# A change to a kernel

A Trainium2 kernel in raw Bass for eight cores. Each change is traced through the code before it is run; then its result is given, and at the end why.

## The inputs

From the reference program:

~~~python
D_MODEL = 1024
BATCH = 8
SEQ = 4096
DEPTH = 1
CHUNK = 64
SUB = 16
N_SUB = CHUNK // SUB
HG_DK = 128
HG_HEADS = D_MODEL // HG_DK
HG_DV = D_MODEL // HG_HEADS
HG_WIDTH = HG_HEADS * HG_DK
HG_VWIDTH = HG_HEADS * HG_DV
CONV_WIDTH = D_MODEL
CONV_TAPS = 31
FFN_HIDDEN = -(-8 * D_MODEL // (3 * 256)) * 256
DEEPNORM_ALPHA = (2 * DEPTH) ** 0.25
DEEPNORM_BETA = (8 * DEPTH) ** -0.25
LN_EPS = 1e-5
IN_WIDTH = 2 * HG_WIDTH + 2 * HG_VWIDTH + 2 * CONV_WIDTH + 2 * D_MODEL
IN_SPLITS = [HG_WIDTH,
             2 * HG_WIDTH,
             2 * HG_WIDTH + HG_VWIDTH,
             2 * HG_WIDTH + 2 * HG_VWIDTH,
             2 * HG_WIDTH + 2 * HG_VWIDTH + CONV_WIDTH,
             2 * HG_WIDTH + 2 * HG_VWIDTH + 2 * CONV_WIDTH,
             2 * HG_WIDTH + 2 * HG_VWIDTH + 2 * CONV_WIDTH + D_MODEL]
kernel_name = "hgrn2_conformer_conv_gated_hybrid"
def setup_inputs(seed: int = 0) -> dict:
    key = jax.random.key(seed)
    ks = jax.random.split(key, 20)
    f32 = jnp.float32
    def nrm(k, shape, scale):
        return jax.random.normal(k, shape, f32) * scale
    return {
        "x": jax.random.normal(ks[0], (BATCH, SEQ, D_MODEL), f32),
        "w_in": nrm(ks[1], (DEPTH, D_MODEL, IN_WIDTH), D_MODEL ** -0.5),
        "lb_param": nrm(ks[2], (DEPTH + 1, HG_WIDTH), 0.1),
        "hg_norm_g": 1.0 + nrm(ks[3], (DEPTH, HG_DV), 0.01),
        "w_hg_out": nrm(ks[4], (DEPTH, HG_VWIDTH, D_MODEL), HG_VWIDTH ** -0.5),
        "conv_w": nrm(ks[5], (DEPTH, CONV_TAPS, CONV_WIDTH), CONV_TAPS ** -0.5),
        "conv_b": nrm(ks[6], (DEPTH, CONV_WIDTH), 0.01),
        "conv_ln_g": 1.0 + nrm(ks[7], (DEPTH, CONV_WIDTH), 0.01),
        "conv_ln_b": nrm(ks[8], (DEPTH, CONV_WIDTH), 0.01),
        "w_conv_out": nrm(ks[9], (DEPTH, CONV_WIDTH, D_MODEL), CONV_WIDTH ** -0.5),
        "w_out": nrm(ks[10], (DEPTH, D_MODEL, D_MODEL), D_MODEL ** -0.5 * DEEPNORM_BETA),
        "ln1_g": 1.0 + nrm(ks[11], (DEPTH, D_MODEL), 0.01),
        "ln1_b": nrm(ks[12], (DEPTH, D_MODEL), 0.01),
        "w_ffn_in": nrm(ks[13], (DEPTH, D_MODEL, 2 * FFN_HIDDEN), D_MODEL ** -0.5),
        "w_ffn_out": nrm(ks[14], (DEPTH, FFN_HIDDEN, D_MODEL), FFN_HIDDEN ** -0.5 * DEEPNORM_BETA),
        "ln2_g": 1.0 + nrm(ks[15], (DEPTH, D_MODEL), 0.01),
        "ln2_b": nrm(ks[16], (DEPTH, D_MODEL), 0.01),
    }
~~~

## The kernel

This version passes the check below. Parts that the changes do not touch are left out, as marked.

~~~python
import itertools
import numpy as np
from contextlib import ExitStack
import concourse.bass as bass
import concourse.mybir as mybir
from concourse.bass_utils import run_bass_kernel_spmd
F32 = mybir.dt.float32
BF16 = mybir.dt.bfloat16
AF = mybir.ActivationFunctionType
ALU = mybir.AluOpType
D = 1024
NH = 8
FFN = 2816
NFF = FFN // 128
TAPS = 31
ALPHA = 2.0 ** 0.25
LN_EPS = 1e-5
RMS_EPS = LN_EPS * 128.0
N_CORES = 8
SEQ = 4096
TS = 512
TW = 158
CG = 16
UW = 33
PAGE = 128
XLAT = 0.1
OVERLAP = {"act": 0.09, "dve": 0.085, "pool": 0.05}
DMA_LAT = {"sp": 2.4, "pool": 4.4}
DMA_SHARE = {"sp": 0.37, "pool": 0.63}
STATS = False
CBIAS = 0
CLEAD = 4
TAILM = 4
MA = 0
TAILN = 1
TBIAS = 0
NW1 = 12
NWARM = 40
NW2 = 27
NCAST = 23
PP_N = 48
CST_N = 132
TAB_N = 128 * 1266
class Queues:
    def __init__(self):
        self.now = 0.0
        self.left = {"sp": [], "pool": []}
    @staticmethod
    def rates(left):
        both = bool(left["sp"]) and bool(left["pool"])
        return {q: (DMA_SHARE[q] if both else 1.0) for q in left if left[q]}
    def run(self, left, now, until):
        while True:
            r = self.rates(left)
            if not r:
                return max(now, until)
            q = min(r, key=lambda k: left[k][0] / r[k])
            step = left[q][0] / r[q]
            if now + step > until:
# ... lines 60 to 66 left out
    def issue(self, q, t, work):
        if t > self.now:
            self.now = self.run(self.left, self.now, t)
        self.left[q].append(work)
        left = {k: list(v) for k, v in self.left.items()}
        now = self.now
        while left[q]:
            r = self.rates(left)
            step = min(left[k][0] / r[k] for k in r)
            now = self.run(left, now, now + step + 1e-9)
        return now + DMA_LAT[q]
class Prog:
    ENGS = ("pe", "act", "dve", "pool", "sp")
    SAME_SYNC = ("act", "dve", "pool")
    TBL_US = 2.5
    PRIO_US = 0.01
    def __init__(self):
        self.ops = []
        self.lastw = {}
        self.readers = {}
        self.dsem_count = {}
        self.epoch = 0
        self.bias = 0
    def add(self, eng, fn, reads=(), writes=(), dsem=None, dur=0.3, lat=0.0, tbl=None, prio=0, nb=0, alts=None):
        i = len(self.ops)
        deps = set()
        for r in reads:
            w = self.lastw.get(r)
            if w is not None:
                deps.add(w)
        for w_ in writes:
            lw = self.lastw.get(w_)
            if lw is not None:
                deps.add(lw)
            deps.update(self.readers.get(w_, ()))
        deps.discard(i)
        for r in reads:
            self.readers.setdefault(r, {})[i] = None
        for w_ in writes:
            self.lastw[w_] = i
            self.readers[w_] = {}
        op = dict(eng=eng, fn=fn, deps=deps, dsem=dsem, sig=False, dval=None, ep=self.epoch,
                  dur=dur, lat=lat, tbl=tbl, prio=i + prio + self.bias, nb=nb, alts=alts)
        if dsem is not None:
            self.dsem_count[dsem] = self.dsem_count.get(dsem, 0) + 16
            op["dval"] = self.dsem_count[dsem]
        self.ops.append(op)
        return i
    def list_schedule(self):
        ops = self.ops
        n = len(ops)
        body = [i for i in range(n) if ops[i]["fn"] is not None]
        tailops = [i for i in range(n) if ops[i]["fn"] is None]
        succ = [[] for _ in range(n)]
        indeg = [0] * n
        last_d = {}
        for i in body:
            ds = set(ops[i]["deps"])
            k = ops[i]["dsem"]
            if k is not None:
                if k in last_d:
                    ds.add(last_d[k])
# ... lines 129 to 137 left out
        def make_ready(i):
            for e_ in (ops[i]["alts"] or (ops[i]["eng"],)):
                ready[e_].append(i)
# ... lines 141 to 146 left out
        while left:
            best = None
            for e in self.ENGS:
                lst = ready[e]
                if not lst:
                    continue
                t_e = max(eng_free[e], min(ready_t[i] for i in lst))
# ... lines 154 to 157 left out
            if e == "act":
                i = min(lst, key=lambda q: (max(t_e, ready_t[q]) + self.PRIO_US * ops[q]["prio"] +
                                            (self.TBL_US if ops[q]["tbl"] not in (None, tbl_cur) else 0.0)))
                t_e = max(t_e, ready_t[i])
            else:
                i = min((q for q in lst if ready_t[q] <= t_e + 1e-9), key=lambda q: ops[q]["prio"])
            op = ops[i]
            if op["alts"]:
                for e_ in op["alts"]:
                    ready[e_].remove(i)
                op["fn"], op["dur"] = op["alts"][e]
                op["eng"], op["alts"] = e, None
            else:
                lst.remove(i)
            dur = op["dur"]
            if e == "act" and op["tbl"] is not None and op["tbl"] != tbl_cur:
                dur += 1.3
                tbl_cur = op["tbl"]
            eng_free[e] = t_e + dur - (0.0 if op["dsem"] else OVERLAP.get(e, 0.0))
            fin = t_e + dur
            if op["dsem"]:
                fin = queues.issue(e, t_e, op["nb"])
            makespan = max(makespan, fin)
            op["t"], op["fin"] = t_e, fin
            order.append(i)
            left -= 1
            for j in succ[i]:
                indeg[j] -= 1
                lat = (0.03 if e != "pe" else 0.0) if ops[j]["eng"] == e and op["dsem"] is None else XLAT
                if fin + lat > ready_t[j]:
                    ready_t[j] = fin + lat
# ... lines 189 to 197 left out
    def finalize(self):
        ops = self.ops
        for op in ops:
            keep = set()
            for d in op["deps"]:
                dop = ops[d]
                if dop["dsem"] is not None:
                    keep.add(d)
                elif dop["eng"] != op["eng"] or op["eng"] in self.SAME_SYNC:
# ... lines 207 to 210 left out
        for op in ops:
            if op["dsem"] is None and op["sig"]:
                k = (op["eng"], op["ep"])
                cnt[k] = cnt.get(k, 0) + 1
# ... lines 215 to 217 left out
        for op in ops:
            need = {}
            for d in op["deps"]:
                dop = ops[d]
                if dop["dsem"] is not None:
                    key, val = ("d", dop["dsem"]), dop["dval"]
                else:
                    key, val = ("e", (dop["eng"], dop["ep"])), dop["sval"]
# ... lines 226 to 233 left out
            op["waits"] = waits
    def emit(self, block, esems, dsems):
        handles = {"pe": block.tensor, "act": block.scalar, "dve": block.vector,
                   "pool": block.gpsimd, "sp": block.sync}
        for ename in self.ENGS:
            myops = [op for op in self.ops if op["eng"] == ename]
            if not myops:
                continue
            def body(eng, myops=myops, ename=ename):
                for op in myops:
                    for (kind, k), val in op["waits"]:
                        eng.wait_ge(dsems[k] if kind == "d" else esems[k], val)
                    if op["fn"] is None:
                        continue
                    inst = op["fn"](eng)
                    if op["dsem"] is not None:
                        inst.then_inc(dsems[op["dsem"]], 16)
                    elif op["sig"]:
                        inst.then_inc(esems[(ename, op["ep"])], 1)
            handles[ename](body)
class Sbuf:
    def __init__(self, nc):
        self.nc = nc
        self.base = (nc.sbuf_base + PAGE - 1) // PAGE * PAGE
        self.end = 229368
        self.names = {}
        self.n = 0
    def at(self, name, off, shape, dt):
        sz = 4 if dt == F32 else 2
        nb = sz
        for d in shape[1:]:
            nb *= d
        assert self.base + off + nb <= self.end, (name, self.base + off + nb - self.end)
        self.n += 1
        nm = f"sb_{name}_{self.n}"
        h = self.nc.alloc_sbuf_tensor_at(nm, shape, dt, offset=self.base + off)
        self.names[h[:].tensor.name] = off
        return h
def build_nc(S):
    NST = S // TS
    NBLK = S // 128
    nc = bass.Bass("TRN2", target_bir_lowering=False)
    def din(name, shape):
        return nc.dram_tensor(name, shape, F32, kind="ExternalInput").ap()
# ... lines 278 to 287 left out
    out_d = nc.dram_tensor("out", [S, D], F32, kind="ExternalOutput").ap()
    w2b_d = nc.dram_tensor("w2b", [NW2, 128, 4096], BF16).ap()
    tabb_t = nc.dram_tensor("tabb", [128, TAB_N // 128], BF16)
    tabb_d = tabb_t.ap()
    tabb_h = tabb_d.tensor
    ons_d = nc.dram_tensor("ons", [NST, 128, 8, TS], BF16).ap()
    ys_d = nc.dram_tensor("ys", [D, S], F32).ap()
    ys_h = ys_d.tensor
    P = Prog()
    A = Sbuf(nc)
    es = ExitStack()
    with es:
        pos = [0]
        def take(nbytes):
            o = pos[0]
            pos[0] += (nbytes + PAGE - 1) // PAGE * PAGE
            return o
        cst = A.at("cst", take(CST_N * 4), [128, CST_N], F32)
        pp = A.at("pp", take(PP_N * 4), [128, PP_N], F32)
        identB = A.at("identB", take(256), [128, 128], BF16)
        ones128 = A.at("ones128", take(256), [128, 128], BF16)
        ones1024 = A.at("ones1024", take(256), [128, 128], BF16)
# ... lines 310 to 327 left out
        to = take(2 * 5120)
# ... lines 329 to 336 left out
        F = [A.at(f"F{i}", take(4096), [128, 2, TS], F32) for i in range(4)]
# ... lines 338 to 347 left out
        U = [A.at(f"U{p}", take(1536), [128, 6, 128], BF16) for p in range(2)]
# ... lines 349 to 353 left out
        def sub(start, end):
            c = [start]
            def f(name, shape, dt):
                nb = 4 if dt == F32 else 2
                for d in shape[1:]:
                    nb *= d
                h = A.at(name, c[0], shape, dt)
                c[0] += (nb + PAGE - 1) // PAGE * PAGE
                assert c[0] <= end, (name, c[0] - end)
                return h
            return f
# ... lines 365 to 370 left out
        R0 = inR("R0", [128, 4, D], F32)
        hT = inR("hT", [128, 8, TS], BF16)
        part = A.at("part", ro + 8192, [128, 8, TS], F32)
        on0 = A.at("on0", ro + 24576, [128, 8, TS], BF16)
# ... lines 375 to 389 left out
        pst = es.enter_context(nc.psum_tensor("pst", [128, 4096], F32))
        psname = {pst[:].tensor.name}
        NEP = 16
        esems = {(e, ep): es.enter_context(nc.semaphore(f"s_{e}_{ep}"))
                 for e in ("pe", "act", "dve", "pool") for ep in range(NEP)}
        dsems = {}
        def keys(ap):
            nm = ap.tensor.name
            dims = [list(d) for d in ap.ap]
            sz = 4 if ap.dtype == F32 else 2
            row = dims[0][0]
            col = ap.offset % row
            if nm in psname:
                last = col + sum(st_ * (n_ - 1) for st_, n_ in dims[1:])
                return [("ps", b) for b in range(col * sz // 2048, last * sz // 2048 + 1)]
            base = A.names[nm]
            dd = []
            for st_, n_ in dims[1:]:
# ... lines 408 to 424 left out
            return [("sb", q) for q in pg]
        def ks(*aps):
            r = []
            for a in aps:
                if a is not None and not isinstance(a, (int, float)):
                    r += keys(a)
            return r
        def fsz(ap):
            n = 1
            for d in ap.shape[1:]:
                n *= d
            return n
        def mmg(lst, er=(), rk=None, fast=True):
            rd, wr, dur = list(er), [], 0.0
            for (o, l, r, s0, s1) in lst:
                if rk is None:
                    rd += ks(l, r)
                wr += ks(o)
                n_ = fsz(r)
                dur += n_ / 2371.0 if n_ >= 128 else 0.0292
            if rk is not None:
                rd += rk
            def fn(e):
                for (o, l, r, s0, s1) in lst:
                    i = e.matmul(o, lhsT=l, rhs=r, start=s0, stop=s1)
                return i
            P.add("pe", fn, rd, set(wr), dur=dur)
        def trg(lst, ident):
            rd, wr = ks(ident), []
            for (o, i_) in lst:
                rd += ks(i_)
                wr += ks(o)
            def fn(e):
                for (o, i_) in lst:
                    i = e.transpose(o, i_, ident)
                return i
            P.add("pe", fn, rd, set(wr), dur=0.056 * len(lst))
        TB = {AF.Tanh: "A", AF.Silu: "A", AF.Ln: "B", AF.Exp: "B", AF.Sigmoid: "C"}
        def act(out, in_, func, scale=None, bias=None, er=(), ew=(), wkeys=None, prio=0):
            kw = {}
            np_ = 0
            if scale is not None:
                kw["scale"] = scale
                np_ += not isinstance(scale, float)
            if bias is not None:
                kw["bias"] = bias
                np_ += not isinstance(bias, float)
            P.add("act", lambda e: e.activation(out=out, in_=in_, func=func, **kw),
                  ks(in_, scale, bias) + list(er), (ks(out) if wkeys is None else wkeys) + list(ew),
                  dur=0.17 + fsz(out) / 1200.0 + 0.1 * np_, tbl=TB.get(func), prio=prio)
        def fast(*aps):
            return all(a.tensor.name not in psname for a in aps)
        def tt_(out, in0, in1, op, eng="dve", wkeys=None):
            d = 0.17 + fsz(out) / 960.0 if eng == "dve" else 0.2 + fsz(out) / 474.0
            P.add(eng, lambda e: e.tensor_tensor(out=out, in0=in0, in1=in1, op=op), ks(in0, in1),
                  ks(out) if wkeys is None else wkeys, dur=d)
        def ts_(out, in0, s1, s2, op0, op1, eng="dve"):
            d = 0.17 + fsz(out) / (1700.0 if fast(in0, out) else 960.0)
            P.add(eng, lambda e: e.tensor_scalar(out=out, in0=in0, scalar1=s1, scalar2=s2, op0=op0, op1=op1),
                  ks(in0, s1, s2), ks(out), dur=d)
        def stt(out, in0, scalar, in1, op0, op1, wkeys=None, er=()):
            P.add("dve", lambda e: e.scalar_tensor_tensor(out=out, in0=in0, scalar=scalar, in1=in1,
                                                          op0=op0, op1=op1), ks(in0, in1, scalar) + list(er),
                  ks(out) if wkeys is None else wkeys, dur=0.17 + fsz(out) / 960.0)
        def cp_any(out, in_, scale=None):
            kw = {} if scale is None else {"scale": scale}
            if scale is None:
                fv = lambda e: e.tensor_copy(out=out, in_=in_)
            else:
                fv = lambda e: e.tensor_scalar(out=out, in0=in_, scalar1=scale, scalar2=None, op0=ALU.mult, op1=ALU.bypass)
            P.add("act", fv, ks(in_), ks(out),
                  alts={"act": (lambda e: e.activation(out=out, in_=in_, func=AF.Copy, **kw), 0.17 + fsz(out) / 1200.0),
                        "dve": (fv, 0.17 + fsz(out) / 960.0)})
        def shifted(out, in_, bias):
            fa = lambda e: e.activation(out=out, in_=in_, func=AF.Identity, bias=bias)
            P.add("act", fa, ks(in_, bias), ks(out), alts={
                "act": (fa, 0.27 + fsz(out) / 1200.0),
                "dve": (lambda e: e.tensor_scalar(out=out, in0=in_, scalar1=bias, scalar2=None, op0=ALU.add, op1=ALU.bypass),
                        0.17 + fsz(out) / 1700.0)})
        def cp(out, in_, eng="dve"):
            if eng == "act":
                P.add("act", lambda e: e.activation(out=out, in_=in_, func=AF.Copy), ks(in_), ks(out),
                      dur=0.17 + fsz(out) / 1200.0)
            else:
                P.add(eng, lambda e: e.tensor_copy(out=out, in_=in_), ks(in_), ks(out),
                      dur=0.17 + fsz(out) / (1920.0 if eng == "dve" and fast(in_, out) else 960.0))
        def memset(ap, v, eng="pool"):
            P.add(eng, lambda e: e.memset(ap, v), [], ks(ap), dur=0.3 + fsz(ap) / 960.0)
        def dma(eng, out, in_, sem, rd=(), wr=(), nbytes=None, prio=0):
            if sem not in dsems:
                dsems[sem] = es.enter_context(nc.semaphore("d_" + sem))
            r_, w_ = list(rd), list(wr)
            if in_.tensor.name in A.names:
                r_ += ks(in_)
            if out.tensor.name in A.names:
                w_ += ks(out)
            P.add(eng, lambda e: e.dma_start(out=out, in_=in_), r_, w_, dsem=sem,
                  dur=0.45 if eng == "sp" else 0.6, prio=prio, nb=nbytes)
        free = {"h": [0, 2, 4], "c": [6, 7]}
        def newps(pool):
            i = free[pool].pop(0)
            return pst[:, i * 512:(i + (2 if pool == "h" else 1)) * 512]
        def relps(pool, *hs):
            for h in hs:
                free[pool].append(keys(h)[0][1])
        cnt = {}
        def rot(name, lst):
            i = cnt.get(name, 0)
            cnt[name] = i + 1
            return lst[i % len(lst)]
        def xload(t, k, n=4, gate=None):
            w = 8 // n
            dma("pool", xT[:, t, k * w:(k + 1) * w, :], xt_d[t, :, k * w:(k + 1) * w, :], f"x{(t % 2) * 4 + k}",
                rd=[] if gate is None else [gate], nbytes=w * 0.89)
        SLOT1 = {0: 0, 1: 1, 8: 4, 2: 2, 9: 3, 3: 4, 4: 0, 10: 1, 5: 3, 6: 2, 11: 4, 7: 1}
        def w1chunk(b, k, gate=None):
            i = SLOT1[b]
            dma("pool", slots[i][:, 2 * k:2 * k + 2, :].rearrange("p a b -> p (a b)"), w1_d[b, :, k * 1024:(k + 1) * 1024],
                f"w{i}{k}", rd=[] if gate is None else [gate], nbytes=2.9)
        ssem = ([f"v{i}" for i in range(7)] + [f"o{i}_{j}" for i in range(2) for j in range(4)] + ["R0", "R1"] +
                [f"t{i}" for i in range(14)])
        def stage(items, n):
            w = 8 // n
            for k in range(n):
                for dst, src, a, eng in items:
                    st = stg[a][:, k * w:(k + 1) * w, :].rearrange("p a b -> p (a b)")
                    dma("sp", st, src[:, k * w * 512:(k + 1) * w * 512], ssem.pop(0), nbytes=1.03 if w == 1 else w * 0.65)
                    out = dst[:, k * w:(k + 1) * w, :].rearrange("p a b -> p (a b)")
                    cp(out, st, eng)
        memset(ones128[:], 1.0 / 128.0, eng="dve")
        warm = pst[:, 3584:3712]
        mmg([(warm, ones128[:], ones128[:], True, True) for _ in range(NWARM)])
        for kc in range(8):
            dma("sp", stg01[:, kc, :], xw_d[:, kc, :], ssem.pop(0), nbytes=1.4)
            cp(slots[SLOT1[8]][:, kc, :], stg01[:, kc, 512:1024])
            cp(xT[:, 0, kc, :], stg01[:, kc, 0:512], "act")
        dma("sp", cst[:], cst_d, "c0", nbytes=2.75)
        dma("sp", pp[:], pp_d, "c1", nbytes=1.0)
        stage([(slots[SLOT1[0]], w1_d[0], 2, "dve")], 4)
        stage([(slots[SLOT1[1]], w1_d[1], 3, "dve")], 4)
# ... lines 565 to 571 left out
        for i in range(2):
            P.add("dve", lambda e, i=i: e.memset(ub[i][:, :, 0:1, :], 0.0), [],
                  [("u", i, "z")] + (ks(stg[3][:]) if i else []), dur=0.9)
        P.bias = 200
        tt_(lbt[:, 3, :], lbp[:, 0, :], lbp[:, 1, :], ALU.subtract)
# ... lines 577 to 580 left out
        P.bias = 0
        glu_done = [0]
        first = []
        def quad(a):
            return a.rearrange("p (a b) -> p a b", b=4)
        def glu_unit(q, blk):
            if blk == 0 and q > 0:
                w1_flush(8 + q)
            W = slots[SLOT1[8 + q]]
            par = q % 2
            if q == 0 and blk < 4:
                if blk == 0:
                    first.extend([newps("c"), newps("c"), newps("h")])
                    first[2:] = [first[2][:, 0:512], first[2][:, 512:1024]]
                    for kc in range(8):
                        mmg([(first[b], xT[:, 0, kc, b * 128:b * 128 + 128], W[:, kc, :],
                              kc == 0, kc == 7) for b in range(4)])
                ps = first[blk]
                sg = rot("sg", sg1)
                act(sg[:], ps[:, 256:512], AF.Tanh, scale=0.5)
                stt(ub[par][:, :, 1 + blk, :], quad(sg[:]), 1.0, quad(ps[:, 0:256]), ALU.add, ALU.mult, wkeys=[("u", par, blk)])
                if blk < 2:
                    relps("c", ps)
                if blk == 3:
                    relps("h", first[2])
                glu_done[0] = blk + 1
                return
            ps = newps("c")
            mmg([(ps, xT[:, blk // 4, kc, blk % 4 * 128:blk % 4 * 128 + 128], W[:, kc, :], kc == 0, kc == 7) for kc in range(8)])
            sg = rot("sg", sg1)
            act(sg[:], ps[:, 256:512], AF.Tanh, scale=0.5)
            stt(ub[par][:, :, 1 + blk, :], quad(sg[:]), 1.0, quad(ps[:, 0:256]), ALU.add, ALU.mult, wkeys=[("u", par, blk)],
                er=[("u", par, "z")])
            relps("c", ps)
            glu_done[0] = q * NBLK + blk + 1
        def conv_load(q, g):
            G = q * CG + g
            T = Tt[G % 2]
            src = bass.AP(tabb_h, G * CG * TW, [[1, 128], [1, CG * TW]])
            dma("sp", T[:], src, f"T{G % 2}", rd=["tabb"] + ([("u", 0, 20)] if G < 2 else []), nbytes=3.6)
        def conv_unit(q, g):
            G = q * CG + g
            T = Tt[G % 2]
            u = ub[q % 2]
            ps = newps("c")
            lst = []
            for gr in range(4):
                for tail in range(2):
                    for j in range(4):
# ... lines 630 to 633 left out
                        rh = T[:, ti + 128:ti + 158] if tail else T[:, ti:ti + 128]
                        lst.append((o, lh, rh, not tail, bool(tail)))
            mmg(lst, rk=ks(T[:], u[:, g * CG // 4:(g + 1) * CG // 4]) + [("u", q % 2, "z")] +
                [("u", q % 2, b) for b in range(NBLK)])
            P.ops[-1]["dur"] = 0.48
            ys = yst[G % 3]
            if NBLK < 32:
# ... lines 641 to 643 left out
            for r0, n in rows:
                cp_any(ys[r0:r0 + n, :, ::-1], ps[r0:r0 + n].rearrange("p (a b) -> p a b", a=4), scale=0.5)
            for jj, (r0, n) in enumerate(rows):
                dst = bass.AP(ys_h, (G * CG + jj) * S, [[128, n], [4 * S, 4], [1, 128]])
                dma("sp", dst, ys[r0:r0 + n], f"y{G % 3}_{jj}", wr=[("ys", G, jj)], nbytes=1.0)
            relps("c", ps)
            if g + 2 < CG:
                conv_load(q, g + 2)
        def c_thread():
            for q in range(5):
# ... lines 654 to 656 left out
                for k in range(NBLK if q < 4 else CG):
# ... lines 658 to 663 left out
                    yield
        c8 = lambda a: a.rearrange("p (c t) -> p c t", t=64)
        flat = lambda a: a.rearrange("p a t -> p (a t)")
        def rms(s):
            p, t = divmod(s, NST)
            pM = newps("h")
            mmg([(pM[:, h * 512:(h + 1) * 512], ones128[:], osq[:, h, :], True, True) for h in range(2)])
            act(flat(rs1[:]), pM, AF.Ln, bias=c_eps_rms, er=[("ln", s + 1)], ew=[("rms", s)])
            relps("h", pM)
            act(flat(rs1[:]), flat(rs1[:]), AF.Exp, scale=-0.5)
            o_ = onst
            tt_(flat(o_[:]), flat(ot[:]), flat(rs1[:]), ALU.mult, wkeys=ks(o_[:]) + [("step", s)])
            dma("sp", ons_d[t, :, 2 * p:2 * p + 2, :], o_[:], f"os{t}", wr=[("ons", t, p)], nbytes=1.6)
        def pair(s):
            p, t = divmod(s, NST)
# ... lines 679 to 685 left out
            def proj(W, c0):
                ps = newps("h")
                for h in range(2):
                    mmg([(ps[:, h * 512:(h + 1) * 512], W[:, kc, c0 + h * 128:c0 + (h + 1) * 128], xT[:, t, kc, :],
                          kc == 0, kc == 7) for kc in range(8)])
                return ps
            if s == 0:
                pf, pq = newps("h"), newps("h")
                for kq in range(4):
                    mmg([(ps[:, h * 512:(h + 1) * 512], Wqf[:, kc, c0 + h * 128:c0 + (h + 1) * 128], xT[:, t, kc, :],
                          kc == 0, kc == 7) for ps, c0 in ((pf, 256), (pq, 0)) for h in range(2)
                         for kc in (2 * kq, 2 * kq + 1)])
            if live:
                ps = pf if s == 0 else proj(Wqf, 256)
                act(flat(F1[:]), ps, AF.Tanh, scale=0.5)
                relps("h", ps)
                yield
            if live:
                ps = pq if s == 0 else proj(Wqf, 0)
                act(flat(F0[:]), ps, AF.Silu)
                relps("h", ps)
                yield
            if s >= 1:
                pT = newps("h")
                pv = pT[:, 0:512].bitcast(BF16)
                Kf = [K3[:, h].rearrange("p c s t -> p (c s t)") for h in range(2)]
                trg([(pv[:, (h * 4 + b) * 128:(h * 4 + b + 1) * 128], Kf[h][:, b * 256:b * 256 + 128])
                     for h in range(2) for b in range(4)], identB[:])
                cp_any(ktm[:].rearrange("p h a b -> p (h a b)"), pv)
                relps("h", pT)
                pA = newps("h")
                mmg([(pA[:, h * 512 + b * 128 + hf * 64:h * 512 + b * 128 + hf * 64 + 64],
                      Kf[h][:, b * 256 + hf * 64:b * 256 + hf * 64 + 128],
                      Qp[:, h, b * 128 + hf * 64:b * 128 + hf * 64 + 64], True, True)
                     for h in range(2) for b in range(4) for hf in range(2)])
                tt_(Am[:].rearrange("p h a b -> p (h a) b"), pA.rearrange("p (a b) -> p a b", a=8),
                    mask.unsqueeze(1).broadcast_to([128, 8, 128]), ALU.mult)
                relps("h", pA)
                yield
            if live:
                if s == 0:
                    ps = newps("h")
                    for kq in range(4):
                        mmg([(ps[:, h * 512:(h + 1) * 512], Woi[:, kc, h * 128:(h + 1) * 128], xT[:, t, kc, :],
                              kc == 0, kc == 7) for h in range(2) for kc in (2 * kq, 2 * kq + 1)])
                else:
                    ps = proj(Woi, 0)
                act(flat(og[s % 2][:]), ps, AF.Silu, ew=[("so", s)])
                relps("h", ps)
                yield
            if s >= 1:
                pK = newps("h")
                mmg([(pK[:, h * 512 + b * 128:h * 512 + (b + 1) * 128], ktm[:, h, b, :],
                      vp[:, b, h * 128:(h + 1) * 128], True, True) for h in range(2) for b in range(4)])
                for b in range(4):
                    for h in range(2):
                        g = tp * 4 + b
                        stt(U[h][:, g % 6, :], U[h][:, (g - 1) % 6, :], rp[:, h, 2 * b:2 * b + 1],
                            pK[:, h * 512 + b * 128:h * 512 + (b + 1) * 128], ALU.mult, ALU.add)
                relps("h", pK)
                yield
            if s >= 1:
                pO = newps("h")
                lst = []
                for h in range(2):
# ... lines 751 to 757 left out
                stt(flat(ot[:]), pO, gn, flat(ogp[:]), ALU.mult, ALU.mult, er=[("sq", s)])
                relps("h", pO)
                yield
            if not live:
                rms(s - 1)
                return
            v = vt
            ps = newps("h")
            for tb in range(4):
                mmg([(ps[:, tb * 256:(tb + 1) * 256], xT[:, t, kc, tb * 128:(tb + 1) * 128], Woi[:, kc, 256:512],
                      kc == 0, kc == 7) for kc in range(8)])
            cp_any(v[:].rearrange("p a b -> p (a b)"), ps)
            relps("h", ps)
            yield
            for h in range(2):
                H = 2 * p + h
                act(F2[:, h, :], F1[:, h, :], AF.Ln, scale=lbt[:, 1, H:H + 1], bias=lbt[:, 3, H:H + 1],
                    er=[("so", s)], ew=[("ln", s)], prio=-40)
                f2r = F2[:, h, ::-1]
                P.add("dve", lambda e, f2r=f2r: e.tensor_tensor_scan(out=f2r, data0=smask[:], data1=f2r, initial=0.0,
                                                                     op0=ALU.mult, op1=ALU.add),
                      ks(F2[:, h, :], smask[:]), ks(F2[:, h, :]), dur=0.15 + 2 * TS / 960.0, prio=-80)
            yield
            for h in range(2):
# ... lines 782 to 805 left out
        NSTEP = 4 * NST
# ... lines 807 to 809 left out
        def w1_next(force=False):
            b, k = w1q[0]
            p_, q_ = w1free[b]
            ok = step_no[0] >= p_ * NST and glu_done[0] >= q_ * NBLK
            assert ok or not force, b
            if ok:
                w1q.pop(0)
                w1chunk(b, k, ((("so", "ln")[k % 2], step_no[0] - 1) if step_no[0] > 1 else ("u", 0, 8)))
            return ok
        def w1_flush(b):
            while any(x[0] == b for x in w1q):
                w1_next(True)
        NUNIT = 4 * NBLK + CG
        CEND = NSTEP - CLEAD
        ct = c_thread()
        done = [0]
        def c_units(n):
            while done[0] < min(n, NUNIT):
                d = done[0]
                if 8 <= d < NBLK - 4 and d % 2 == 0:
                    xload(d // 4 + 1, d % 4 // 2, 2, ("u", 0, d - 4))
                P.bias = CBIAS if d > 3 else 0
                next(ct)
                P.bias = 0
                done[0] += 1
        c_units(4)
        dma("pool", identB[:], id_d, "c3", rd=[("u", 0, 3)], nbytes=2.7)
        free["a"] = [6, 7, 0, 1, 2, 3, 4, 5]
        w2seq = [0, 4] * 4 + [0, 4, 2, 1] * 2 + [5, 6, 2, 1, 0, 4] * 64
        def group(b):
            return range(0, 9) if b < 9 else range(9, NCAST) if b < NCAST else range(NCAST, NW2)
        def w2load(b, KC=8):
            i = w2seq.pop(0)
            dma("sp", slots[i][:, 0:KC, :].rearrange("p a b -> p (a b)"), w2b_d[b, :, 0:KC * 512], f"v{i}",
                rd=[("w2b", k, q) for k in group(b) for q in range(2)], nbytes=3.0 * KC / 8)
            return slots[i]
        def cast(b, k, gate):
            dma("pool", w2b_d[b, :, k * 2048:(k + 1) * 2048], w2_d[b, :, k * 2048:(k + 1) * 2048], f"cw{group(b)[0]}",
                rd=[gate], wr=[("w2b", b, k)], nbytes=3.4)
        def loads(i):
            if i > 0:
                dma("pool", xT2[:], xt_d[i], "xT2", nbytes=5.2)
            dma("sp", (on2 if i else on0)[:], ons_d[i], "on2", rd=[("ons", i, p) for p in range(4)], nbytes=3.8)
        def load_cpre(i, qs=range(4)):
            for q in qs:
                src = bass.AP(ys_h, 2 * q * 128 * S + i * TS, [[S, 128], [128 * S, 2], [1, TS]])
                dma("sp", cpre[:, 2 * q:2 * q + 2, :], src, f"cp{q}",
                    rd=[("ys", G, jj) for G in range(q * CG, (q + 1) * CG) for jj in range(4)], nbytes=1.6)
        def load_R(i):
            src = x_d[i * TS:(i + 1) * TS, :].rearrange("(tb p) d -> p tb d", p=128)
            dma("sp", Rb[i % 2][:], src, f"R{i % 2}", rd=[("out", i - 1)], nbytes=7.2)
        def conv_ln(i):
            sc = scr2 if i else scr2[:4]
            pool = "a" if i else "c"
            if i < 2:
                if i:
                    pS1, pS2 = newps(pool), newps(pool)
                for j in range(8):
                    xb, sq = (hT[:, 2 * j % 8, :], hT[:, 2 * j % 8 + 1, :]) if i else (un[:, j, :], mixed[:, j, :])
                    shifted(xb, cpre[:, j, :], cb[:, j:j + 1])
                    act(sq, cpre[:, j, :], AF.Square, bias=cb[:, j:j + 1])
# ... lines 871 to 873 left out
                if i == 0:
                    pS1, pS2 = newps(pool), newps(pool)
                    mmg([(ps, ones1024[:], src[:, j, :], j == 0, j == 7) for ps, src in ((pS1, un), (pS2, mixed))
                         for j in range(8)])
            else:
# ... lines 879 to 890 left out
                cp(b2[:], S2[:])
                pS1, pS2 = newps(pool), newps(pool)
                mmg([(pS1, ones1024[:], b1[:], True, True)])
                mmg([(pS2, ones1024[:], b2[:], True, True)])
# ... lines 895 to 897 left out
            tt_(var[:], pS2, m2[:], ALU.subtract)
            relps(pool, pS1, pS2)
            lv = rot("scr2", sc)
            act(lv[:], var[:], AF.Ln, bias=c_eps_ln)
# ... lines 902 to 909 left out
        def merge(i, pool="a", cs=(1, 0)):
            for j in range(8):
                W = w2load(j)
                g_ = []
                for c in cs:
                    src = (xT2, on2, un) if i else (xT[:, 0], on0, un)
                    ps, py = newps(pool), newps(pool)
                    mmg([(ps, W[:, kc, c * 128:(c + 1) * 128], src[0][:, kc, :], kc == 0, kc == 7) for kc in range(8)])
                    mmg([(py, W[:, kc, (c + 2) * 128:(c + 3) * 128], src[c + 1][:, kc, :], kc == 0, kc == 7) for kc in range(8)])
                    sa = part[:, j, :] if cs == (0,) else rot("scr2", scr2 if i else scr2[:4])[:]
                    act(sa, ps, AF.Tanh, scale=0.5)
                    stt(sa, sa, 1.0, py, ALU.add, ALU.mult)
                    relps(pool, ps, py)
                    g_.append(sa)
                if cs == (1,):
# ... lines 925 to 927 left out
                yield
        def layer_norm(R, tb, gi, eps, pool=False, halves=None):
            st_ = stt_[tb]
            rk = R[:, tb, :]
            for q in range(2):
                P.add("dve", lambda e, q=q: e.bn_stats(out=st_[:, q * 6:q * 6 + 6], in_=R[:, tb, q * 512:(q + 1) * 512]),
                      ks(R[:, tb, q * 512:(q + 1) * 512]), ks(st_[:, 0:12]), dur=0.7)
            P.add("dve", lambda e: e.bn_aggr(out=st_[:, 12:14], in_=st_[:, 0:12]), ks(st_[:]), ks(st_[:]), dur=0.2)
            mean, rstd, nb = st_[:, 12:13], st_[:, 15:16], st_[:, 16:17]
            ts_(st_[:, 14:15], st_[:, 13:14], eps, None, ALU.add, ALU.bypass)
            P.add("pool", lambda e: e.tensor_tensor(out=rstd, in0=st_[:, 14:15], in1=cst[:, 131:132], op=ALU.pow),
                  ks(st_[:], cst[:]), ks(st_[:]), dur=0.5)
            if pool:
                P.add("pool", lambda e: e.tensor_scalar(out=nb, in0=mean, scalar1=rstd, scalar2=-1.0,
                                                        op0=ALU.mult, op1=ALU.mult), ks(st_[:]), ks(st_[:]), dur=0.4)
                act(rk, rk, AF.Identity, scale=rstd, bias=nb)
                tt_(rk, rk, lnt[:, gi, :], ALU.mult, eng="pool")
                tt_(rk, rk, lnt[:, gi + 1, :], ALU.add, eng="pool")
            elif halves:
                for h in range(2):
                    c = slice(h * 512, (h + 1) * 512)
                    stt(R[:, tb, c], R[:, tb, c], mean, lnt[:, gi, c], ALU.subtract, ALU.mult)
                    stt(R[:, tb, c], R[:, tb, c], rstd, lnt[:, gi + 1, c], ALU.mult, ALU.add)
                    halves(c)
            else:
                stt(rk, rk, mean, lnt[:, gi, :], ALU.subtract, ALU.mult)
                stt(rk, rk, rstd, lnt[:, gi + 1, :], ALU.mult, ALU.add)
        def outproj(i):
            R = Rb[i % 2]
            Ws = [w2load(8), w2load(9)]
            for tb in range(4):
                for nb in range(2):
                    ps = newps("a")
                    mmg([(ps, mixed[:, kc, tb * 128:(tb + 1) * 128], Ws[nb][:, kc, :], kc == 0, kc == 7)
                         for kc in range(8)])
                    r = R[:, tb, nb * 512:(nb + 1) * 512]
                    stt(r, r, 2.0 * ALPHA, ps, ALU.mult, ALU.add, wkeys=ks(r) + [("out", i)])
                    relps("a", ps)
                layer_norm(R, tb, 0, 4.0 * LN_EPS)
                yield
        def h_trans(i):
            R = Rb[i % 2]
            for tb in range(4):
                b = rot("hb", hb)
                cp(b[:], R[:, tb, :], eng="act")
                ps = newps("a")
                pv = ps.bitcast(BF16)
                trg([(pv[:, kc * 128:(kc + 1) * 128], b[:, kc * 128:(kc + 1) * 128]) for kc in range(8)], identB[:])
                cp_any(hT[:, :, tb * 128:(tb + 1) * 128], pv[:, 0:1024].rearrange("p (a b) -> p a b", a=8))
                relps("a", ps)
                yield
        def ffn1(i):
            for jj in range(NFF):
                if jj % 2 == 0:
                    W = w2load(10 + jj // 2)
                split = jj < 2 and i in (0, NST - 1)
                if jj == 0 and split:
                    first[:] = [newps("a") for _ in range(4)]
                    for t0 in (0, TS // 2):
                        for ps, c in zip(first, (0, 256, 128, 384)):
                            mmg([(ps[:, t0:t0 + TS // 2], W[:, kc, c:c + 128], hT[:, kc, t0:t0 + TS // 2], kc == 0, kc == 7)
                                 for kc in range(8)])
                if split:
                    pg, pu = first[2 * jj:2 * jj + 2]
                else:
                    pg, pu = newps("a"), newps("a")
                    jc = (jj % 2) * 128
                    for ps, c in ((pg, jc), (pu, 256 + jc)):
                        mmg([(ps, W[:, kc, c:c + 128], hT[:, kc, :], kc == 0, kc == 7) for kc in range(8)])
                sg = rot("scr2", scr2)
                act(sg[:], pg, AF.Silu)
                tt_(actb[:, jj, :], sg[:], pu, ALU.mult, wkeys=ks(actb[:, jj, :]) + [("f", i, jj)])
                if i == 0 and jj < 2 * (NW2 - NCAST):
                    cast(NCAST + jj // 2, jj % 2, ("f", 0, jj))
                relps("a", pg, pu)
                yield
        def ffn2(i):
            R = Rb[i % 2]
            Ws, last = {}, i == NST - 1
            for tb, nb in sorted(itertools.product(range(4), range(2)), key=lambda q: q if last else q[::-1]):
                if nb not in Ws:
                    Ws[nb] = [w2load(21 + nb * 3 + g, 8 if g < 2 else 6) for g in range(3)]
                ps = newps("a")
                for k0, k1 in ((0, 16), (16, NFF)):
                    mmg([(ps, actb[:, kc, tb * 128:(tb + 1) * 128], Ws[nb][kc // 8][:, kc % 8, :], kc == 0, kc == NFF - 1)
                         for kc in range(k0, k1)])
                r = R[:, tb, nb * 512:(nb + 1) * 512]
                stt(r, r, ALPHA, ps, ALU.mult, ALU.add)
                relps("a", ps)
                if nb == 1:
                    def store(c, n=1.2):
                        dma("sp", out_d[i * TS + tb * 128:i * TS + (tb + 1) * 128, c], R[:, tb, c], f"o{i % 2}_{tb}",
                            nbytes=n)
                    if last and tb == 3:
                        layer_norm(R, tb, 2, LN_EPS, halves=store)
                    else:
                        layer_norm(R, tb, 2, LN_EPS, True)
                        store(slice(0, D), 2.8)
                yield
        def run(*gens):
            gens = list(gens)
            while gens:
                for g in list(gens):
                    try:
                        next(g)
                    except StopIteration:
                        gens.remove(g)
        def tail_a():
            loads(0)
            yield from merge(0, "c", (0,))
        def tail_b():
            load_cpre(0, range(3))
            while done[0] < NUNIT:
                yield
            load_cpre(0, (3,))
            yield from conv_ln(0)
            load_cpre(1)
            yield
        ta, tl, ended = tail_a(), tail_b(), []
        def steps_of(gen, n):
            P.bias = TBIAS
            for _ in range(n):
                if gen not in ended and next(gen, "end") == "end":
                    ended.append(gen)
            P.bias = 0
            return gen in ended
        for s in range(NSTEP + 1):
# ... lines 1055 to 1075 left out
            if s == 1:
                dma("pool", tabb_d, tab_d, "tb", rd=[("u", 0, 10)], wr=["tabb"], nbytes=2.7)
            b0, b1 = [max(0, min(NCAST, ((k - 2) * NCAST) // (NSTEP * 3 // 4 - 2))) for k in (s, s + 1)]
            for b in range(b0, b1):
# ... lines 1080 to 1082 left out
        P.epoch = 7
# ... lines 1084 to 1086 left out
        P.epoch = 8
        load_R(0)
        dma("sp", lnt[:].rearrange("p a b -> p (a b)"), lnp_d, "c2", nbytes=9.0)
        loads(1)
        run(conv_ln(1))
        load_cpre(2)
        run(outproj(0))
        load_R(1)
        m1, ht = merge(1), h_trans(0)
        for k in range(4):
            next(m1)
        run(m1, ht)
        loads(2)
        run(ffn1(0), conv_ln(2))
        for i in range(1, NST):
            P.epoch = 8 + i
            if i + 2 < NST:
                load_cpre(i + 2)
            f2, ht = ffn2(i - 1), h_trans(i)
            for k in range(4):
                next(f2)
            run(outproj(i))
            for k in range(4):
                next(f2)
                if k:
                    next(ht)
            run(f2, ht)
            if i + 1 < NST:
                load_R(i + 1)
# ... lines 1116 to 1121 left out
        run(ffn2(NST - 1))
        P.add("sp", None)
        fin = P.ops[-1]
        P.list_schedule()
        print("list schedule: estimated makespan %.0f us, %d ops" % (P.est_makespan, len(P.ops)))
        if STATS:
            for ep in range(NEP):
                o = [x for x in P.ops if x["ep"] == ep and x["fn"] is not None]
                if o:
                    t0 = min(x["t"] for x in o)
                    t1 = max(x["t"] + x["dur"] for x in o)
                    seq = [x["tbl"] for x in P.ops if x["eng"] == "act" and x["ep"] == ep and x["tbl"]]
                    print(ep, "%.0f %.0f" % (t0, t1), {e: round(sum(x["dur"] for x in o if x["eng"] == e)) for e in P.ENGS},
                          "tables", sum(a != b for a, b in zip(seq, seq[1:])))
        P.finalize()
        print("largest semaphore value", P.max_sval, "dma sems", len(dsems), "sbuf end", fend)
        fin["waits"] = [(("d", k), v) for k, v in P.dsem_count.items() if k[0] == "o" and k[1] not in "ns"]
        block = es.enter_context(nc.Block())
        P.emit(block, esems, dsems)
    return nc
def make_consts():
    c = np.zeros((128, CST_N), np.float32)
    p = np.arange(128)[:, None]
    t = np.arange(128)[None, :]
    c[:, 0:128] = (p >= t).astype(np.float32)
    c[:, 128] = RMS_EPS
    c[:, 129] = LN_EPS
    c[:, 130] = 4.0 * LN_EPS
    c[:, 131] = -0.5
    return c
def pack_params(lb_param, hg_norm_g, conv_b, conv_ln_g, conv_ln_b):
    pp = np.zeros((128, PP_N), np.float32)
    pp[:, 0:16] = lb_param.reshape(2, NH, 128).transpose(2, 0, 1).reshape(128, 16)
    pp[:, 16] = hg_norm_g.reshape(128)
    pp[:, 20:28] = conv_b.reshape(8, 128).T
    pp[:, 28:36] = conv_ln_g.reshape(8, 128).T
    pp[:, 36:44] = conv_ln_b.reshape(8, 128).T
    return pp
def pack_weights(w_in, w_hg, w_cv, w_out, w_f1, w_f2):
    def blk(cols):
        b = np.concatenate(cols, axis=1)
        kc = b.shape[0] // 128
        o = np.zeros((128, 8, 512), np.float32)
        o[:, 0:kc, :] = b.reshape(kc, 128, 512).transpose(1, 0, 2)
        return o.reshape(128, 4096)
    def sl(w, a, n):
        return w[:, a:a + n]
# ... lines 1169 to 1175 left out
    for j in range(8):
        w2.append(blk([sl(w_in, 6144 + j * 128, 128), sl(w_in, 7168 + j * 128, 128), sl(w_hg, j * 128, 128),
                       sl(w_cv, j * 128, 128)]))
    for nb in range(2):
        w2.append(blk([sl(w_out, nb * 512, 512)]))
    for j in range(11):
        w2.append(blk([sl(w_f1, j * 256, 256), sl(w_f1, FFN + j * 256, 256)]))
    for nb in range(2):
        for g in range(3):
            w2.append(blk([w_f2[g * 1024:min(FFN, (g + 1) * 1024), nb * 512:(nb + 1) * 512]]))
    return np.stack(w1), np.stack(w2)
def pack_taps(conv_w):
    tab = np.zeros(TAB_N, np.float32)
    base = np.arange(D) * TW + 127
    for d in range(TAPS):
        tab[base + d] = conv_w[TAPS - 1 - d]
    return tab.reshape(128, TAB_N // 128)
def make_in_maps(x, w_in, lb_param, hg_norm_g, w_hg_out, conv_w, conv_b, conv_ln_g, conv_ln_b,
                 w_conv_out, w_out, ln1_g, ln1_b, w_ffn_in, w_ffn_out, ln2_g, ln2_b):
    f = lambda a: np.ascontiguousarray(np.asarray(a, dtype=np.float32))
    pp = pack_params(f(lb_param), f(hg_norm_g)[0], f(conv_b)[0], f(conv_ln_g)[0], f(conv_ln_b)[0])
    lnp = np.ascontiguousarray(np.broadcast_to(
# ... lines 1198 to 1205 left out
def block_reversed(a):
    return np.ascontiguousarray(a.reshape(-1, a.shape[-2] // 128, 128, D)[:, :, ::-1]).reshape(a.shape)
def post(out):
    return block_reversed(np.asarray(out, dtype=np.float32))
def build_for_sim(inp, S):
    return build_nc(S), make_in_maps(**inp)[0]
def kernel(**inputs):
    in_maps = make_in_maps(**inputs)
    nc = build_nc(SEQ)
    res = run_bass_kernel_spmd(nc, in_maps, core_ids=list(range(N_CORES)))
    return post(np.stack([np.asarray(r["out"], dtype=np.float32) for r in res.results], axis=0))
~~~

## The check

Each version is built for the chip and then run in the instruction-level simulator with its race detector on. The run must end, and the outputs must be finite and agree with the reference within bounds. A version can fail by a data race, a semaphore race, a deadlock, NaN or inf, wrong values, a read of memory that it has not written, or a refusal by the build. The simulator fills memory that was never written with NaN and refuses most reads of bytes that still belong to an earlier tile.

## Change 1, to the kernel above

~~~diff
--- before.py
+++ after.py
@@ -970,11 +970,12 @@
             for tb in range(4):
                 b = rot("hb", hb)
                 cp(b[:], R[:, tb, :], eng="act")
-                ps = newps("a")
-                pv = ps.bitcast(BF16)
-                trg([(pv[:, kc * 128:(kc + 1) * 128], b[:, kc * 128:(kc + 1) * 128]) for kc in range(8)], identB[:])
-                cp_any(hT[:, :, tb * 128:(tb + 1) * 128], pv[:, 0:1024].rearrange("p (a b) -> p a b", a=8))
-                relps("a", ps)
+                out, in_ = hT[:, :, tb * 128:(tb + 1) * 128], b[:]
+                nm = "ht"
+                if nm not in dsems:
+                    dsems[nm] = es.enter_context(nc.semaphore("d_" + nm))
+                P.add("sp", lambda e, out=out, in_=in_: e.dma_start_transpose(out=out, in_=in_), ks(in_), ks(out), dsem=nm,
+                      dur=0.45, nb=2.0)
                 yield
         def ffn1(i):
             for jj in range(NFF):
~~~

### Trace

1. The diff has one hunk, in `h_trans`. It removes `newps("a")`, the bitcast view `pv`, the eight PE transposes `trg`, the copy `cp_any` and `relps`. It adds one `dma_start_transpose` on `sp` per `tb`, from `b[:]` (one of `hb`, bf16, 1024 columns by use) to `hT[:, :, tb*128:(tb+1)*128]` (128 x 8 x 128 bf16), with one new semaphore `d_ht` for every call.

2. Values. The old code put `b[:, kc*128:(kc+1)*128]` transposed at `hT[:, kc, tb*128:...]`: `hT[p, kc, t] = b[t, kc*128+p]`. The new call takes a [128, 1024] input and a [128, 8, 128] output. A transpose of [128, 1024] is [1024, 128]; split by 128 rows, row `kc*128+p` lands at `[p, kc, :]`, if the builder takes the 3-D output that way. The printed lines do not show that method's shape rule; the shape is the natural blocked form. The element count is equal: 131072 on both sides.

3. Legality. The Trainium skill's page on DMA says the plain DMA transpose is HWDGE only, has a 2-byte dtype, writes to SBUF, needs a partition dimension that is a multiple of 16 and 32-byte alignment. Here the queue is `sp`, the dtype is bf16, the destination SBUF, 128 partitions, and `tb*256` bytes inside rows on pages of 128 bytes. All hold.

4. PSUM accounting. The removed `newps`/`relps` pair was balanced, so `free["a"]` keeps its count; only bank rotation shifts. Since banks are tracked by `keys` through `lastw` and `readers`, a different rotation is followed by dependencies.

5. Data dependencies. `cp(b[:], R[:, tb, :], eng="act")` writes the pages of `b`; the DMA reads `ks(in_)`, so it waits on act. It writes `ks(out)`, so earlier readers of `hT` (`ffn1` of the previous tile) come into its deps, and later matmuls wait on `("d","ht")`. The next `cp` into the same `hb` slot waits through `readers`. Other writers of `hT` in `conv_ln` (`xb, sq` at i = 1) are tracked by the same keys.

6. Semaphore. `dsem_count["ht"]` goes 16, 32, 48, 64 for tile 0, and to 512 for NST = 8. Are two of these DMAs in flight together on one semaphore? For i = 0, `tb` 0 to 3 read different `b` slots (if `hb` has two or more) and write different column ranges of `hT`. Does tb = 1's DMA depend on tb = 0's? `keys` works by pages: `hT[:, :, 0:128]` covers 256 bytes per kc row at stride 1024, so pages 0,1 of each row; tb = 1 covers pages 2,3. With 128-byte pages the writes are disjoint, and no dependence arises. With `hb` of n slots, tb = n waits for the act copy, which waits for tb = 0's read; neighbours remain unordered.

7. What waits then exist? The act copy reusing slot 0 waits for `d_ht >= 16` (tb = 0), while tb = 1's DMA may already be issued and be adding to `d_ht`. The skill's page on DMA states that two DMAs in flight sharing a semaphore let a wait of 16·(k+1) pass through the later DMA's increments. `ffn1` split with t0 = 0 also reads only `hT` columns 0:256, needing `d_ht >= 32` while tb = 2 and 3 may be in flight.

8. Does `list_schedule` close it? It has `if k in last_d: ds.add(last_d[k])`, ordering DMAs of one semaphore in the schedule; `ds` is a copy by `set(ops[i]["deps"])`, so that edge never enters `op["deps"]`, which `finalize` turns into waits. Lines after it are left out, but the printed one shows the copy. So issue order alone separates tb = 0 from tb = 1, and issue order is not completion order on this engine.

9. Do existing DMAs avoid this pattern? `dma` names give each buffer its own semaphore: `o{i % 2}_{tb}`, `y{G % 3}_{jj}`, `xT2`; reuse is ordered through the buffer itself. The `cw` group of casts does share, but `w2load` lists every block in the group, so its wait is for the group's total. `os{t}` is reused across pairs and `loads` waits on all. The new `ht` has intermediate waits, which these lack.

10. Spacing of tb steps: within `run(m1, ht)` the act copies and DMAs come close together, against a latency near 2 us; overlap is possible though not assured by any dependence. A detector that checks unordered increments needs no actual overlap.

11. Transposes all issue from `sp`, one stream, so the cross-stream corruption does not arise. `identB` stays used by `pair`. The tail wait covers only `o` semaphores; `ht` is consumed by `ffn1`.

12. Weighing: legality seems to hold, data order is tracked, and the shared `d_ht` has waits at intermediate values while neighbouring increments are unordered. The forecast is a semaphore race; a refusal over the 3-D output is the smaller risk.

Verdict before the run: it fails with a semaphore race (chance of passing: 10 in 100).

### Result

The version failed with a semaphore race.

~~~text
SemaphoreRace: SP (I-24733) increments semaphore 234:d_ht from 16 to 32 and is not ordered after Activation (I-17440)'s wait for it >= 16, which can be met by SP (I-24722) (incremented it to 16) and also by this update: on hardware the wait may pass after either.
~~~

## Trying a fix

Steps 7 and 8 found it: Activation (I-17440), reusing an `hb` buffer, waits for `d_ht >= 16`, counting SP (I-24722); SP (I-24733) can raise 16 to 32 unordered. The repair must separate the in-flight `tb` transposes, as `o{i % 2}_{tb}` does for stores.

~~~diff
--- before.py
+++ after.py
@@ -972,5 +972,5 @@
                 cp(b[:], R[:, tb, :], eng="act")
                 out, in_ = hT[:, :, tb * 128:(tb + 1) * 128], b[:]
-                nm = "ht"
+                nm = f"ht{tb}"
                 if nm not in dsems:
                     dsems[nm] = es.enter_context(nc.semaphore("d_" + nm))
~~~

Each semaphore now counts one column block. Its next transpose follows the `ffn1` matmuls that read that block and waited for its previous count, so its increment is ordered after the counted one. Three more semaphores bring the count nearer 256; from number 234 they likely fit. The race may have hidden wrong values from the 3-D output form, which is the main remaining risk. Chance of passing: 82 in 100.

The patched version passed the check.

The run confirms that the patch removes the reported race and that the check accepts the values; it was not run on a chip. It cures the fault, keeps the overlap and costs three semaphores. The cause calls I-17440 "reusing an `hb` buffer" as a fact; that is likely, since the message names no buffer and the line that sizes `hb` is left out. "Must separate" is too strong: ordering neighbouring transposes would also do.

## Why change 1 failed

On a semaphore raised only by DMAs, a raise that a `>=` wait did not count must be ordered after that wait or after the raises that it counted. The detector's message states the first half. The Trainium skill's page on DMA gives the ground: the engines that carry a DMA raise its semaphore separately as each finishes, so two transfers in flight on one semaphore can pass a wait before the first has landed. A chip could therefore overwrite `b` while it is still being read; not run there. Before the change these lines had no DMA: PE transposes and a copy through PSUM did the work, each raising its own engine's semaphore.

The trace in hindsight. The forecast was right. Steps 6 to 8 decided it. Step 9 is false where it ends by saying that the older semaphores lack intermediate waits. `xT2`, for one, is raised by `loads(1)` and again by `loads(2)`, and the matmuls of `merge(1)` wait for the first value; it is safe because the second load must wait for the readers of the buffer, as step 9 itself says of reuse. What set `ht` apart was that this order was missing, not that it had such waits. Step 9 is also too broad in saying that each buffer has its own semaphore: `loads` puts both `on0` and `on2` on the semaphore named `"on2"`. The slot count of `hb` is on a left-out line, so step 6's "two or more" was an assumption; the message fits it. Two slots would make neighbouring `tb` read different ones; for `tb` 0 to 3 all to differ, as step 6 says, four are needed. Step 2 left the operand shape rule open and step 12 kept a refusal as a smaller risk; the patched version makes the same call with the same operands, so the simulator check accepts both its form and its values. That settles nothing about a chip.

To carry over. When new DMAs in a loop share one semaphore, check that each raise is ordered after every wait for a smaller value, or after the raises that the wait counted; disjoint buffers give no such order, and a scheduler edge that never becomes a wait does not either.
